# A change to a kernel

A Trainium2 kernel in Tile. Each change is traced through the code before it is run; then its result is given, and at the end why.

## The inputs

From the reference program:

~~~python
D_MODEL = 1024
BATCH = 1
SEQ = 512
DEPTH = 2
GRID_W = 64
CTX_LEN = 256
N_MIXERS = 2
N_RET_LAYERS = (DEPTH + 1) // 2
N_DIFF_LAYERS = DEPTH // 2
RET_HEADS = 4
RET_DK = D_MODEL // RET_HEADS
RET_DV = 2 * RET_DK
RET_CHUNK = 128
RET_IN = 2 * RET_HEADS * RET_DK + 3 * RET_HEADS * RET_DV
DIFF_HEADS = 8
DIFF_D = D_MODEL // (2 * DIFF_HEADS)
DIFF_Q_BLOCK = 128
FFN_HIDDEN = ((8 * D_MODEL // 3 + 127) // 128) * 128
CONV_W = 3
ROPE_BASE = 10000.0
EPS = 1e-6
kernel_name = "hybrid_retention_diffattn_dit"
_drawn_inputs = setup_inputs
def setup_inputs(seed: int = 0) -> dict:
    key = jax.random.key(seed)
    ks = jax.random.split(key, 24)
    f32 = jnp.float32
    nrm = lambda k, s, sc: jax.random.normal(k, s, f32) * sc
    base_logit = jnp.log(2.0 ** (5.0 + jnp.arange(RET_HEADS, dtype=f32)) - 1.0)
    return {
        "x": nrm(ks[0], (BATCH, SEQ, D_MODEL), 1.0),
        "c": nrm(ks[1], (BATCH, D_MODEL), 1.0),
        "ctx": nrm(ks[2], (BATCH, CTX_LEN, D_MODEL), 1.0),
        "c_ctx": nrm(ks[3], (D_MODEL,), 1.0),
        "ada_w": nrm(ks[4], (DEPTH, D_MODEL, 6 * D_MODEL), 0.5 * D_MODEL ** -0.5),
        "ada_b": nrm(ks[5], (DEPTH, 6 * D_MODEL), 0.02),
        "norm_g": 1.0 + nrm(ks[6], (DEPTH, 4, D_MODEL), 0.1),
        "ret_w_in": nrm(ks[7], (N_RET_LAYERS, D_MODEL, RET_IN), D_MODEL ** -0.5),
        "ret_w_out": nrm(ks[8], (N_RET_LAYERS, RET_HEADS * RET_DV, D_MODEL), (RET_HEADS * RET_DV) ** -0.5),
        "ret_decay_f": base_logit + nrm(ks[9], (N_RET_LAYERS, RET_HEADS), 0.05),
        "ret_decay_b": base_logit + nrm(ks[10], (N_RET_LAYERS, RET_HEADS), 0.05),
        "diff_w_in": nrm(ks[11], (N_DIFF_LAYERS, D_MODEL, 3 * D_MODEL), D_MODEL ** -0.5),
        "diff_w_out": nrm(ks[12], (N_DIFF_LAYERS, D_MODEL, D_MODEL), D_MODEL ** -0.5),
        "diff_lq1": nrm(ks[13], (N_DIFF_LAYERS, DIFF_D), 0.1),
        "diff_lk1": nrm(ks[14], (N_DIFF_LAYERS, DIFF_D), 0.1),
        "diff_lq2": nrm(ks[15], (N_DIFF_LAYERS, DIFF_D), 0.1),
        "diff_lk2": nrm(ks[16], (N_DIFF_LAYERS, DIFF_D), 0.1),
        "diff_subln": 1.0 + nrm(ks[17], (N_DIFF_LAYERS, 2 * DIFF_D), 0.1),
        "ffn_w_up": nrm(ks[18], (DEPTH, D_MODEL, 2 * FFN_HIDDEN), D_MODEL ** -0.5),
        "ffn_conv_w": nrm(ks[19], (DEPTH, CONV_W, FFN_HIDDEN), CONV_W ** -0.5),
        "ffn_conv_b": nrm(ks[20], (DEPTH, FFN_HIDDEN), 0.02),
        "ffn_w_down": nrm(ks[21], (DEPTH, FFN_HIDDEN, D_MODEL), FFN_HIDDEN ** -0.5),
    }
def setup_inputs(seed=0):
    import zlib
    import numpy as np
    out = dict(_drawn_inputs(seed))
    spreads = {}
    factors = {'diff_lq1': 4.972,
     'diff_lk1': 7.7,
     'diff_lq2': 4.893,
     'diff_lk2': 6.9,
     'ffn_conv_b': 7.842}
    for name, (base, spread) in spreads.items():
        noise = np.random.default_rng([zlib.crc32(name.encode()), seed]).standard_normal(out[name].shape)
        drawn = base * np.exp(spread * noise) if base else spread * noise
        out[name] = __import__('jax').numpy.asarray(drawn.astype(out[name].dtype))
    for name, factor in factors.items():
        out[name] = (out[name] * factor).astype(out[name].dtype)
    return out
~~~

## The kernel

This version passes the check below. Parts that the changes do not touch are left out, as marked.

~~~python
import math
from contextlib import ExitStack
import concourse.bass as bass
import concourse.tile as tile
from concourse import mybir
from concourse.masks import make_identity
from concourse._compat import with_exitstack
F32 = mybir.dt.float32
F32R = mybir.dt.float32r
BF16 = mybir.dt.bfloat16
AF = mybir.ActivationFunctionType
ALU = mybir.AluOpType
AX = mybir.AxisListType
PSUM = bass.MemoryType.PSUM
DRAM = bass.MemoryType.DRAM
P = 128
D = 1024
KT = 8
SEQ = 512
CTX = 256
NF = 22
EPS = 1e-6
AHEAD = 300
LAM_INIT = 0.8 - 0.6 * math.exp(-0.3)
@with_exitstack
def tile_hybrid_backbone(ctx: ExitStack, tc: tile.TileContext, A, out, dbg=None):
    nc = tc.nc
    ctx.enter_context(tc.manual_schedule(engines={mybir.EngineType.SP, mybir.EngineType.PE}))
    cst = ctx.enter_context(tc.tile_pool(name="cst", bufs=1))
    wp = ctx.enter_context(tc.tile_pool(name="wp", bufs=1))
    sp = ctx.enter_context(tc.tile_pool(name="sp", bufs=1))
    stp = ctx.enter_context(tc.tile_pool(name="stp", bufs=1))
    dr = ctx.enter_context(tc.tile_pool(name="dr", bufs=1, space=DRAM))
    def s2(dt=F32, shape=(P, 512), name="s2"):
        return sp.tile(list(shape), dt, tag="s2", name=name, bufs=48)
    def s6(dt=F32, shape=(P, 1536), name="s6"):
        return sp.tile(list(shape), dt, tag="s6", name=name, bufs=8)
    def t2(shape=(P, 512), dt=F32, name="t2"):
        return sp.tile(list(shape), dt, tag="t2", name=name, bufs=6)
    def st(w=8, name="st"):
        return stp.tile([P, w], F32, tag="st", name=name, bufs=24)
    def sub(o, a, b):
        nc.vector.tensor_tensor(out=o, in0=a, in1=b, op=ALU.subtract)
    def split(h, l, x, eng=None):
        nc.scalar.activation(out=h, in_=x, func=AF.Copy)
        (eng or nc.vector).tensor_tensor(out=l, in0=x, in1=h.bitcast(F32), op=ALU.subtract)
    def load_raw(src, big=False):
        raw = s6(name="wraw")[:, :1024] if big else wp.tile([P, 1024], F32, tag="wraw", name="wraw", bufs=3)
        nc.sync.dma_start(out=raw if len(src.shape) == 2 else raw.rearrange("p (a b) -> p a b", a=2), in_=src)
        return raw
    class W:
        def __init__(self, src, late=False, eng=None, big=False):
            raw = load_raw(src, big)
            with tc.high_priority(offset=AHEAD):
                self.make(raw, late, eng)
        def make(self, raw, late, eng):
            if late == "s6":
                self.n = 1024
                self.H, self.L = [s6(F32R, name="wlH")], [s6(F32R, name="wlL")]
                split(self.H[0][:, :1024], self.L[0][:, :1024], raw, eng)
            elif late:
                self.n = 512
                self.H = [s2(F32R, name="wlH") for _ in range(2)]
                self.L = [s2(F32R, name="wlL") for _ in range(2)]
                for i in range(2):
                    split(self.H[i], self.L[i], raw[:, i * 512 : i * 512 + 512], eng)
            else:
                self.n = 1024
                self.H = [wp.tile([P, 1024], F32R, tag="wH", name="wH", bufs=2)]
                self.L = [wp.tile([P, 1024], F32R, tag="wL", name="wL", bufs=2)]
                split(self.H[0], self.L[0], raw, eng)
        def __call__(self, c, n):
            i, o = divmod(c, self.n)
            return self.H[i][:, o : o + n], self.L[i][:, o : o + n]
    def mm3(ps, l, r, first, last):
        nc.tensor.matmul(ps, l[0], r[0], start=first, stop=False)
        nc.tensor.matmul(ps, l[0], r[1], start=False, stop=False)
        nc.tensor.matmul(ps, l[1], r[0], start=False, stop=last)
    ident = cst.tile([P, P], F32, name="ident")
    make_identity(nc, ident)
    ones = cst.tile([P, P], F32, name="ones")
    nc.vector.memset(ones, 1.0)
    onesr = cst.tile([P, P], F32R, name="onesr")
    nc.scalar.activation(out=onesr, in_=ones, func=AF.Copy)
    mhalf = cst.tile([P, 8], F32, name="mhalf")
    nc.vector.memset(mhalf, -0.5)
    mone = cst.tile([P, 1], F32, name="mone")
    nc.vector.memset(mone, -1.0)
    csil = cst.tile([P, KT, 2], F32, name="csil")
    nc.sync.dma_start(out=csil, in_=A["cT"])
    nc.scalar.activation(out=csil, in_=csil, func=AF.Silu)
    cs = cst.tile([P, KT, 4], F32R, name="cs")
    nc.scalar.activation(out=cs[:, :, 0:2], in_=csil, func=AF.Copy)
    sub(cs[:, :, 2:4], csil, cs[:, :, 0:2].bitcast(F32))
    sel = cst.tile([4, 2], F32, name="sel")
    adab = cst.tile([P, 2, 6, KT], F32, name="adab")
    gn = cst.tile([P, 2, 4, KT], F32, name="gn")
    cw = cst.tile([P, 2, NF, 4], F32, name="cw")
    adaF = cst.tile([P, 2, 2, 6, KT], F32, name="adaF")
    subg = cst.tile([P, 1], F32, name="subg")
    nlam = cst.tile([P, 1], F32, name="nlam")
    lg = cst.tile([P, 8], F32, name="lg")
    etile = cst.tile([P, 8], F32, name="etile")
    nc.vector.memset(etile, math.e)
    def rsq(dst, ss, n, w):
        nc.gpsimd.tensor_scalar(out=dst, in0=ss, scalar1=1.0 / n, scalar2=EPS, op0=ALU.mult, op1=ALU.add)
        nc.gpsimd.tensor_tensor(out=dst, in0=dst, in1=mhalf[:, :w], op=ALU.pow)
    def rstd_of(h0, h1):
        s = st()
        for i, hh in enumerate((h0, h1)):
            j = t2(dt=BF16, name="junk")
            nc.scalar.activation(out=j, in_=hh, func=AF.Square, scale=D ** -0.5, accum_out=s[:, i : i + 1])
        nc.gpsimd.tensor_scalar(out=s[:, 2:3], in0=s[:, 0:1], scalar1=s[:, 1:2], scalar2=EPS, op0=ALU.add, op1=ALU.add)
        nc.gpsimd.tensor_tensor(out=s[:, 3:4], in0=s[:, 2:3], in1=mhalf[:, 0:1], op=ALU.pow)
        return s[:, 3:4]
    yTd = dr.tile([16, P, 768], F32, name="yTd")
    h1d = dr.tile([768, D], F32, name="h1d")
    h2d = dr.tile([512, D], F32, name="h2d")
    h3d = dr.tile([512, D], F32, name="h3d")
    gd = dr.tile([8, 8, P], F32, name="gd")
    x_in, ctx_in = A["x"], A["ctx"]
    def tok_src(t):
        return x_in[t * P : (t + 1) * P, :] if t < 4 else ctx_in[(t - 4) * P : (t - 3) * P, :]
    def load_h(src):
        hs = [s2(name="hin"), s2(name="hin")]
        for i in range(2):
            nc.sync.dma_start(out=hs[i], in_=src[:, i * 512 : (i + 1) * 512])
        return hs
    def ada_unit(cb, layer, chunk, ft, vecs, idx):
        raw = load_raw(A["ada_rest"][idx])
        for n, v in enumerate(vecs):
            o = raw if n == len(vecs) - 1 else t2((P, 1024), BF16, name="adaj")
            nc.vector.tensor_tensor_reduce(
                out=o, in0=raw, in1=cb[:, v, :], scale=1.0, scalar=0.0, op0=ALU.mult, op1=ALU.add,
                accum_out=adaF[:, layer, v, chunk, ft : ft + 1])
    def ada_finish(layer, chunk, v):
        m = adaF[:, layer, v, chunk, :]
        b = adab[:, layer, chunk, :]
        nc.vector.tensor_tensor(out=m, in0=m, in1=b, op=ALU.add)
        if chunk in (1, 4):
            nc.vector.scalar_tensor_tensor(out=m, in0=m, scalar=1.0, in1=gn[:, layer, 0 if chunk == 1 else 2, :],
                                           op0=ALU.add, op1=ALU.mult)
        if chunk in (2, 5):
            nc.vector.tensor_tensor(out=m, in0=m, in1=gn[:, layer, 1 if chunk == 2 else 3, :], op=ALU.mult)
    def gate_row(psp, layer, chunk, v):
        i = layer * 4 + (0 if chunk == 2 else 2) + v
        ps = psp.tile([P, 512], F32, tag="b", name="psg")
        nc.tensor.transpose(ps[:8, :P], adaF[:, layer, v, chunk, :], ident)
        r = t2(name="grow")
        nc.scalar.activation(out=r[:8, :P], in_=ps[:8, :P], func=AF.Copy)
        nc.gpsimd.dma_start(out=gd[i], in_=r[:8, :P])
    def load_gate(layer, chunk, v):
        i = layer * 4 + (0 if chunk == 2 else 2) + v
        g = [s2(name="G"), s2(name="G")]
        row = gd[i].rearrange("a b -> (a b)")
        for n in range(2):
            nc.sync.dma_start(out=g[n], in_=row[n * 512 : (n + 1) * 512].partition_broadcast(P))
        return g
    class UT:
        def __init__(self):
            self.xH = [s2(F32R, name="uxH") for _ in range(KT)]
            self.xL = [s2(F32R, name="uxL") for _ in range(KT)]
            self.cH = self.cL = None
        def add_ctx(self):
            self.cH = [s2(F32R, (P, 2, 256), name="ucH") for _ in range(4)]
            self.cL = [s2(F32R, (P, 2, 256), name="ucL") for _ in range(4)]
        def part(self, p, k):
            if p == "c":
                return self.cH[k // 2][:, k % 2, :], self.cL[k // 2][:, k % 2, :]
            if isinstance(p, int) and p >= 4:
                o = slice((p - 4) * P, (p - 3) * P)
                return self.cH[k // 2][:, k % 2, o], self.cL[k // 2][:, k % 2, o]
            o = slice(p * P, (p + 1) * P) if isinstance(p, int) else {
                "x": slice(0, 512), "g0": slice(0, 256), "g1": slice(256, 512)}[p]
            return self.xH[k][:, o], self.xL[k][:, o]
    def scaled(hs, inplace=False):
        r = rstd_of(hs[0], hs[1])
        xn = hs if inplace else [s2(name="xn"), s2(name="xn")]
        for i in range(2):
            nc.vector.tensor_scalar(out=xn[i], in0=hs[i], scalar1=r, scalar2=None, op0=ALU.mult)
        return xn
    def to_u(ps, n, k, u, p, layer, sub_i, v):
        sh, sc = (0, 1) if sub_i == 0 else (3, 4)
        H, L = u.part(p, k)
        uf = t2((P, n), name="uf")
        a, b = adaF[:, layer, v, sc, k : k + 1], adaF[:, layer, v, sh, k : k + 1]
        if k % 2 == 0:
            nc.scalar.activation(out=uf, in_=ps, func=AF.Identity, scale=a, bias=b)
        else:
            nc.vector.tensor_scalar(out=uf, in0=ps, scalar1=a, scalar2=b, op0=ALU.mult, op1=ALU.add)
        split(H, L, uf)
    def norm_pair(psp, u, p, xn, layer, sub_i, tag="b"):
        for kp in range(4):
            ps = psp.tile([P, 2, 256], F32, tag=tag, name="pst")
            for kk in range(2):
                k = kp * 2 + kk
                for j in range(2):
                    nc.tensor.transpose(ps[:, kk, j * P : (j + 1) * P],
                                        xn[j][k // 4][:, (k % 4) * P : (k % 4 + 1) * P], ident)
            for kk in range(2):
                to_u(ps[:, kk, :], 256, kp * 2 + kk, u, p, layer, sub_i, 1 if p == "c" else 0)
    def proj_tok(psp, u, units, toks, evac, first=None):
        pss = [psp.tile([P, 512], F32, tag="b", name="psa") for _ in toks]
        for n, src in enumerate(units):
            w = first if n == 0 and first else W(src)
            for kk in range(2):
                k = n * 2 + kk
                for i, t in enumerate(toks):
                    mm3(pss[i], u.part(t, k), w(kk * 512, 512), k == 0, k == KT - 1)
        for i, t in enumerate(toks):
            evac(t, pss[i])
    def feat(u, w, ps, p):
        for k in range(KT):
            mm3(ps, w(k * P, P), u.part(p, k), k == 0, k == KT - 1)
    def finish_a(ps, G, hp):
        r = rstd_of(ps[0], ps[1])
        tmp = []
        for i in range(2):
            tmp.append(t2(name="ft"))
            nc.vector.tensor_tensor(out=tmp[i], in0=ps[i], in1=G[i], op=ALU.mult)
        hn = [s2(name="hn"), s2(name="hn")]
        for i in range(2):
            nc.vector.scalar_tensor_tensor(out=hn[i], in0=tmp[i], scalar=r, in1=hp[i], op0=ALU.mult, op1=ALU.add)
        return hn
    def store(dst, hn):
        for i in range(2):
            nc.sync.dma_start(out=dst[:, i * 512 : (i + 1) * 512], in_=hn[i])
    class FFNUp:
        def __init__(self, psp, u, layer, withc, between):
            self.psp, self.u, self.layer, self.withc, self.between = psp, u, layer, withc, between
            self.hx, self.hc, self.w, self.ps = [], [], {}, {}
        def weights(self, f, gv, late):
            if (f, gv) not in self.w:
                self.w[f, gv] = W(A["up"][self.layer, 2 * f + gv], late)
            return self.w[f, gv]
        def run(self, f, gv, p, late=False):
            for _ in self.steps(f, gv, p, late):
                pass
        def steps(self, f, gv, p, late=False):
            w = self.weights(f, gv, late)
            key = (f, gv, "c" if p == "c" else "x")
            if key not in self.ps:
                self.ps[key] = self.psp.tile([P, 512], F32, tag="b", name="psf")
            o = {"x": slice(0, 512), "g0": slice(0, 256), "g1": slice(256, 512), "c": slice(0, 256)}[p]
            for k in range(KT):
                mm3(self.ps[key][:, o], w(k * P, P), self.u.part(p, k), k == 0, k == KT - 1)
                yield
        def conv(self, f, p):
            layer = self.layer
            if p == "x":
                if f % 3 == 0:
                    self.xt = s6(shape=(P, 3, 512), name="hTx")
                self.hx.append(self.xt[:, f % 3, :])
                dst, n = self.hx[f], 512
            else:
                if f % 2 == 0:
                    self.ct = s2(shape=(P, 2, 256), name="hTc")
                self.hc.append(self.ct[:, f % 2, :])
                dst, n = self.hc[f], 256
            g, v = self.ps.pop((f, 0, p)), self.ps.pop((f, 1, p))
# ... lines 261 to 269 left out
        def rest(self, f0):
            parts = ("x", "c") if self.withc else ("x",)
            for f in range(f0, NF):
                for gv in range(2):
                    for p in parts:
                        self.run(f, gv, p)
                    self.between()
                for p in parts:
                    self.conv(f, p)
    def lhs_x(src):
        def at(k):
            x = src(k)
            H, L = s2(F32R, name="lxH"), s2(F32R, name="lxL")
            with tc.high_priority(offset=AHEAD):
                split(H, L, x)
            return lambda t: (H[:, t * P : (t + 1) * P], L[:, t * P : (t + 1) * P])
        return at
    def lhs_c(src):
        def at(k):
            x = src(k)
            HL = s2(F32R, (P, 2, 256), name="lcHL")
            with tc.high_priority(offset=AHEAD):
                split(HL[:, 0, :], HL[:, 1, :], x)
            return lambda t: (HL[:, 0, (t - 4) * P : (t - 3) * P], HL[:, 1, (t - 4) * P : (t - 3) * P])
        return at
    l0 = tc.tile_pool(name="l0", bufs=1)
    l0p = l0.__enter__()
    psA = tc.tile_pool(name="psA", bufs=8, space=PSUM)
    psp = psA.__enter__()
    bank = lambda name, shape=(P, 512): psp.tile(list(shape), F32, tag="b", name=name)
    U = UT()
    win = A["ret_in"]
    wada = {}
    RAW = (0, 1)
    def ada_mm(k):
        ps = bank("psada")
        n = 2 if k in RAW else 4
        for kh in range(2):
            w = wada.pop((k, kh))
            for q in range(4):
                first, last = kh == 0 and q == 0, kh == 1 and q == 3
                if k in RAW:
                    nc.tensor.matmul(ps[:2, :256], csil[:, kh * 4 + q, :], w[:, q * 256 : q * 256 + 256], start=first, stop=last)
                    continue
                H, L = w(q * 256, 256)
# ... lines 315 to 320 left out
    def ada_fin(k, row):
        pf = bank("psadaf")
        for s in range(2):
            n = 2 if k in RAW else 4
            nc.tensor.matmul(pf[:, 2 * s : 2 * s + 2], row[:n, s * P : (s + 1) * P], sel[:n, :], start=True, stop=True)
        for s in range(2):
            nc.vector.tensor_scalar(out=adaF[:, 0, :, s, k], in0=pf[:, 2 * s : 2 * s + 2],
                                    scalar1=adab[:, 0, s, k : k + 1], scalar2=None, op0=ALU.add)
        nc.vector.tensor_scalar(out=adaF[:, 0, :, 1, k], in0=adaF[:, 0, :, 1, k], scalar1=1.0,
                                scalar2=gn[:, 0, 0, k : k + 1], op0=ALU.add, op1=ALU.mult)
    def ada_w(k):
        for kh in range(2):
            if k in RAW:
                wada[k, kh] = load_raw(A["ada0"][k * 2 + kh], True)
                continue
            wada[k, kh] = W(A["ada0"][k * 2 + kh], late=k % 2 == 1, eng=nc.gpsimd if 2 * k + kh in (5, 9, 13, 4, 6, 0) else None, big=True)
    def scale_in(hs):
        r = rstd_of(hs[0], hs[1])
        for i in range(2):
            nc.vector.tensor_scalar(out=hs[i], in0=hs[i], scalar1=r, scalar2=None, op0=ALU.mult)
    def xpose_x(k):
        ps = bank("pst")
        for t in range(4):
            nc.tensor.transpose(ps[:, t * P : (t + 1) * P], xs[t][k // 4][:, (k % 4) * P : (k % 4 + 1) * P], ident)
        return ps
    def warm(n):
        ps = bank("warm")
        for _ in range(n):
            nc.tensor.matmul(ps[:, :P], ones, ones, start=True, stop=True)
    warm(13)
    ada_w(0)
    xs = [load_h(tok_src(t)) for t in range(4)]
    for dst, src in ((sel, "sel"), (adab, "adab"), (gn, "gn")):
        nc.sync.dma_start(out=dst, in_=A[src])
    for t in range(4):
        scale_in(xs[t])
    rows_, gw = {}, {}
    def u_of(k, between=lambda: None):
        ps = xpose_x(k)
        between()
        ada_fin(k, rows_.pop(k))
        to_u(ps, 512, k, U, "x", 0, 0, 0)
    rows_[0] = ada_mm(0)
    ada_w(1)
    gw[0] = W(win[0], late=True)
    warm(2)
    u_of(0)
# ... lines 368 to 370 left out
    def gate_x(k, t):
        mm3(gpx[t], U.part(t, k), gw[k // 2]((k % 2) * 512, 512), k == 0, k == KT - 1)
    for k in range(KT):
        if k % 2 == 1 and k < 7:
            gw[k // 2 + 1] = W(win[k // 2 + 1], late=True)
        if k + 3 < KT:
            ada_w(k + 3)
# ... lines 378 to 391 left out
    def silu_to(t, ps):
        gates[t] = s2(name="gate")
        nc.scalar.activation(out=gates[t], in_=ps, func=AF.Silu)
    for t in range(4):
        silu_to(t, gpx[t])
    def first_ctx():
        U.add_ctx()
        norm_pair(psp, U, "c", xs[4:6], 0, 0)
    def first_gate_ctx():
        for t in (4, 5):
            ps = bank("psa")
            for k in range(KT):
                mm3(ps, U.part(t, k), gw[k // 2]((k % 2) * 512, 512), k == 0, k == KT - 1)
            silu_to(t, ps)
    cb = l0p.tile([P, 2, 1024], F32, name="cb")
    rcos = l0p.tile([P, 512], F32, name="rcos")
    rsin = l0p.tile([P, 512], F32, name="rsin")
    def constants():
# ... lines 410 to 421 left out
        nc.vector.tensor_reduce(out=ls[:, 0:2], in_=lj[:, :128].rearrange("p (a b) -> p a b", a=2), axis=AX.X, op=ALU.add)
        nc.gpsimd.tensor_tensor(out=ls[:, 2:4], in0=etile[:, 0:2], in1=ls[:, 0:2], op=ALU.pow)
        nc.vector.tensor_tensor(out=ls[:, 4:5], in0=ls[:, 3:4], in1=ls[:, 2:3], op=ALU.subtract)
        nc.vector.tensor_scalar(out=nlam, in0=ls[:, 4:5], scalar1=-LAM_INIT, scalar2=None, op0=ALU.add)
# ... lines 426 to 429 left out
        nc.vector.tensor_tensor(out=z, in0=nd, in1=dec, op=ALU.min)
        nc.gpsimd.tensor_tensor(out=z, in0=etile, in1=z, op=ALU.pow)
        nc.vector.tensor_scalar(out=z2, in0=z, scalar1=2.0, scalar2=None, op0=ALU.add)
        nc.vector.reciprocal(out=z2, in_=z2)
# ... lines 434 to 449 left out
    def ada_next(n=1):
        for _ in range(n):
            i = ada_at[0]
            if i >= len(ada_list):
                return
            ada_at[0] += 1
            layer, c, f, vecs = ada_list[i]
            ada_unit(cb, layer, c, f, vecs, i)
            if f == KT - 1:
                for v in vecs:
                    ada_finish(layer, c, v)
                    if c in (2, 5):
                        grows.append((layer, c, v))
    def flush_rows(psp):
        while grows:
            gate_row(psp, *grows.pop(0))
    def y_out(h, yg):
        for fp in range(2):
# ... lines 468 to 474 left out
            for f in range(2):
                nc.gpsimd.dma_start(out=yTd[h * 4 + 2 * fp + f, :, 512:768], in_=o[:, f, :])
        for f in range(4):
            ps = bank("psy")
# ... lines 479 to 481 left out
            nc.scalar.activation(out=o, in_=ps, func=AF.Copy)
            nc.gpsimd.dma_start(out=yTd[h * 4 + f, :, 0:512], in_=o)
    prev_y = None
    for h in range(4):
        w0 = h * 16
        qk = []
        for qi in range(2):
            px = [bank("psqx") for _ in range(2)]
            pc = bank("psqc", (P, 2, 256))
            for c in range(2):
                w = qw.pop(0) if qw else W(win[w0 + 4 + 2 * qi + c])
                feat(U, w, px[c], "x")
                if h == 0 and qi == 0 and c == 0:
                    first_ctx()
                    qw.append(W(win[5]))
                    constants()
                    first_gate_ctx()
                feat(U, w, pc[:, c, :], "c")
                if prev_y is not None and c == 0:
                    y_out(h - 1, prev_y)
                    prev_y = None
            hl = []
            for c in range(2):
# ... lines 505 to 508 left out
                H, L = s2(F32R, name="qxH"), s2(F32R, name="qxL")
                split(H, L, a)
                hl.append((H, L))
            cH, cL = s2(F32R, (P, 2, 256), name="qcH"), s2(F32R, (P, 2, 256), name="qcL")
            nc.scalar.activation(out=cH, in_=pc, func=AF.Copy)
            sub(cL, pc, cH.bitcast(F32))
            qk.append((hl, cH, cL))
            if h > 0 and qi == 1:
                gfirst = W(win[w0])
            ada_next(2)
        (qx, qcH, qcL), (kx, kcH, kcL) = qk
        Ms = []
        for d in range(2):
            M = l0p.tile([P, 768], F32, tag=f"M{d}", name=f"M{d}")
            nc.sync.dma_start(out=M, in_=A["dtab"][d])
            nc.scalar.activation(out=M, in_=M, func=AF.Exp, scale=lg[:, 4 * d + h : 4 * d + h + 1])
            if d == 0:
                nc.gpsimd.affine_select(out=M[:, :P], in_=M[:, :P], compare_op=ALU.is_ge, fill=0.0, base=0,
                                        pattern=[[1, P]], channel_multiplier=-1)
            else:
                nc.gpsimd.affine_select(out=M[:, 640:], in_=M[:, 640:], compare_op=ALU.is_ge, fill=0.0, base=0,
                                        pattern=[[-1, P]], channel_multiplier=1)
            Ms.append(M)
        if h > 0:
            gates = {}
# ... lines 534 to 546 left out
        def put(d, key, ps, i0, n, m0):
            pi, o = offs[d][key]
            H, L = pk[d][2 * pi][:, o : o + n], pk[d][2 * pi + 1][:, o : o + n]
            tmp = t2(name="ptmp")
            nc.vector.scalar_tensor_tensor(out=tmp[:, :n], in0=ps[:, i0 : i0 + n], scalar=1.0 / 16.0,
                                           in1=Ms[d][:, m0 : m0 + n], op0=ALU.mult, op1=ALU.mult)
            split(H, L, tmp[:, :n])
            blk[d][key] = (H, L, i0)
# ... lines 555 to 572 left out
        V = {}
        def split_v(t, ps):
            H, L = s2(F32R, name="vH"), s2(F32R, name="vL")
            nc.scalar.activation(out=H, in_=ps, func=AF.Copy)
            sub(L, ps, H.bitcast(F32))
            V[t] = (H, L)
        proj_tok(psp, U, [win[w0 + 8 + i] for i in range(4)], (4, 5, 0, 1, 2, 3), split_v)
        ada_next(3)
        def retain(d, i, gate):
# ... lines 582 to 588 left out
            ps = bank("pso")
            for n, (key, j) in enumerate(terms):
                H, L, i0 = blk[d][key]
                o = ii * P - i0
                mm3(ps, (H[:, o : o + P], L[:, o : o + P]), V[j], n == 0, n == len(terms) - 1)
            s = st()
            junk = t2(dt=BF16, name="junk")
# ... lines 596 to 608 left out
    def load_y(lo, hi):
        def at(k):
            y = s2(name="yin")
            nc.sync.dma_start(out=y[:, : hi - lo], in_=yTd[k, :, lo:hi])
            return y[:, : hi - lo]
        return at
    rows = lambda a, t: a[t * P : (t + 1) * P, :]
    def sublayer_out(nk, unit, lx, lc, chunk, prev, dst_x, dst_c, layer, sub_i, hook, pre):
        G = load_gate(0, chunk, 0)
        pss, hp = {}, []
        def run(t, k, w, lt):
            for n in range(2):
                mm3(pss[t][n], lt(t), w(n * 512, 512), k == 0, k == nk - 1)
        for k in range(nk - 2):
# ... lines 623 to 629 left out
            if k >= nk - 6:
                hp.append(load_h(prev(len(hp))))
        last = [(k, W(unit(k), "s6" if k == nk - 1 else False), lx(k)) for k in (nk - 2, nk - 1)]
        Gc = load_gate(0, chunk, 1)
        wcs, lcs = [], {}
        def ahead(k):
            for j in range(min(k + 3, nk - 1) + 1):
                if j not in lcs:
                    lcs[j] = lc(j)
                if j == len(wcs) and j <= k + 2:
                    wcs.append(W(unit(j), "s6" if j % 2 == 0 else False))
        ahead(0)
        for t in range(4):
            for k, w, lt in last:
# ... lines 644 to 647 left out
        def fin(t):
            hs[t] = finish_a(pss[t], G, hp[t])
        def sc(t):
            xn[t] = scaled(hs[t], t < 4)
        def tr(g):
            norm_pair(psp, u, f"g{g}", [xn[2 * g], xn[2 * g + 1]], layer, sub_i)
        fin(0)
        fin(1)
        def keep(t):
            store(dst_x(t), hs[t])
# ... lines 658 to 662 left out
        for k in range(nk):
            ahead(k)
            if k in side:
                side[k]()
# ... lines 667 to 676 left out
        def ctx_part():
            if dst_c is not None:
                for t in (4, 5):
                    store(dst_c(t), hs[t])
            u.add_ctx()
            norm_pair(psp, u, "c", [xn[4], xn[5]], layer, sub_i)
        return u, ctx_part, first
    up0 = {}
    def pre_up():
        return [W(A["up"][0, i], True) for i in range(2)]
    u, ctx_part, first = sublayer_out(
        16, lambda k: A["ret_out"][k], lhs_x(load_y(0, 512)), lhs_c(load_y(512, 768)), 2, tok_src,
        lambda t: rows(h1d, t), lambda t: rows(h1d, t), 0, 1, lambda: y_out(3, prev_y), pre_up)
    flush_rows(psp)
    F = FFNUp(psp, u, 0, True, ada_next)
# ... lines 692 to 705 left out
    F.rest(2)
    ada_next(len(ada_list))
    din = A["diff_in"]
    def pre_in():
        return [W(din[i], True) for i in (2, 3)]
    u, ctx_part, first = sublayer_out(
        NF, lambda k: A["down"][0, k], lhs_x(lambda k: F.hx[k]), lhs_c(lambda k: F.hc[k]), 5, lambda t: rows(h1d, t),
        lambda t: rows(h2d, t), None, 1, 0, lambda: flush_rows(psp), pre_in)
    if dbg is not None:
        nc.gpsimd.dma_start(out=dbg["h1"], in_=h1d)
        nc.gpsimd.dma_start(out=dbg["h2"], in_=h2d)
    U = u
    lo, hi = slice(0, 64), slice(64, 128)
    l0.__exit__(None, None, None)
    l1 = tc.tile_pool(name="l1", bufs=1, reuse_waits="tile")
    l1p = l1.__enter__()
    x2 = lambda name, shape=(P, 512): l1p.tile(list(shape), F32R, tag="x2", name=name, bufs=7)
    dcos = l1p.tile([P, 512], F32, name="dcos")
    dsin = l1p.tile([P, 512], F32, name="dsin")
    nc.gpsimd.dma_start(out=dcos, in_=A["rope1"][0])
    nc.gpsimd.dma_start(out=dsin, in_=A["rope1"][1])
    soon = lambda: tc.high_priority(offset=AHEAD)
    def rope(ps, eng=None, add=None):
        r, s = t2(name="dr"), t2(name="ds")
        with soon():
            nc.vector.stream_shuffle(s, ps, mask=[(i + 16) % 32 for i in range(32)])
            nc.vector.tensor_tensor(out=r, in0=ps, in1=dcos, op=ALU.mult)
        (eng or nc.vector).tensor_tensor(out=s, in0=s, in1=dsin, op=ALU.mult)
        (add or nc.vector).tensor_tensor(out=r, in0=r, in1=s, op=ALU.add)
        return r
    class QK:
        pass
    def q_split(o, px, eng=None, add=None):
        q = rope(px, eng, add)
        o.q1, o.q2 = (x2("q1"), s2(F32R, name="ql1")), (x2("q2"), s2(F32R, name="ql2"))
        for (H, L), a in ((o.q1, lo), (o.q2, hi)):
            for b in (lo, hi):
                nc.scalar.activation(out=H[b, :], in_=q[a, :], func=AF.Copy, scale=0.125)
            for b in (lo, hi):
                nc.vector.scalar_tensor_tensor(out=L[b, :], in0=q[a, :], scalar=0.125, in1=H[a, :].bitcast(F32),
                                               op0=ALU.mult, op1=ALU.subtract)
    def k_split(o, px, eng=None, add=None):
        kr = rope(px, eng, add)
        o.k1, o.k2 = s2(F32R, name="k1"), s2(F32R, name="k2")
        for dst, a, b in ((o.k1, lo, hi), (o.k2, hi, lo)):
            nc.scalar.activation(out=dst[a, :], in_=kr[a, :], func=AF.Copy)
            sub(dst[b, :], kr[a, :], dst[a, :].bitcast(F32))
    def kc_split(o, pc):
        o.kc = s2(F32R, (P, 2, 256), name="kc")
        for i, a, b in ((0, lo, hi), (1, hi, lo)):
            nc.scalar.activation(out=o.kc[a, i, :], in_=pc[a, :256], func=AF.Copy)
            sub(o.kc[b, i, :], pc[a, :256], o.kc[a, i, :].bitcast(F32))
# ... lines 758 to 764 left out
    v0 = [bank("psv", (P, 2, 256)) for _ in range(3)]
    wv = [W(din[i]) for i in range(2)]
    def v_tiles(ps, wv, tp):
        for k in range(KT):
            w = wv[k // 4]((k % 4) * 256, 256)
            for j in range(2):
                mm3(ps[:, j, :], U.part(2 * tp + j, k), w, k == 0 and j == 0, k == KT - 1 and j == 1)
                yield
    def v_split(ps):
        H, L = s2(F32R, (P, 2, 256), name="dvH"), s2(F32R, (P, 2, 256), name="dvL")
        nc.scalar.activation(out=H, in_=ps, func=AF.Copy)
        sub(L, ps, H.bitcast(F32))
        return H, L
    vs = {0: []}
    k0c = bank("pskc")
    for tp in range(2):
        for _ in v_tiles(v0[tp], wv, tp):
            pass
        vs[0].append(v_split(v0[tp]))
    feat(U, first[1], k0c[:, :256], "c")
    kc_split(qks[0], k0c)
    for _ in v_tiles(v0[2], wv, 2):
        pass
    vs[0].append(v_split(v0[2]))
    psA.__exit__(None, None, None)
    psB = tc.tile_pool(name="psB", bufs=1, space=PSUM, reuse_waits="tile")
    psp = psB.__enter__()
    NB = {"b": 2, "pt": 2, "po": 1, "s3": 1}
    class Banks:
        def tile(self, shape, dt, tag, name):
            return psp.tile(list(shape), dt, tag=tag, name=name, bufs=NB[tag])
    pb = Banks()
    bt = lambda tag, name, shape=(P, 512): pb.tile(shape, F32, tag, name)
    def feat_steps(w, ps, p):
        for k in range(KT):
            mm3(ps, w(k * P, P), U.part(p, k), k == 0, k == KT - 1)
            yield
            if p == "x":
                yield
    def qk_steps(hd):
        o = qks[hd] = QK()
        wi = (hd // 2) * 6 + 2 + (hd % 2) * 2
        w = W(din[wi], eng=getattr(nc, 'gpsimd'))
        ps = bt("b", "psq")
        prio = lambda: tc.high_priority(offset=0 if hd < 7 else 0)
        yield from feat_steps(w, ps, "x")
        with prio():
            q_split(o, ps, *((getattr(nc, 'gpsimd'), getattr(nc, 'gpsimd')) if hd < 7 else ()))
        w = W(din[wi + 1], eng=getattr(nc, 'vector'))
        ps = bt("b", "psk")
        yield from feat_steps(w, ps, "x")
        with prio():
            k_split(o, ps, *((getattr(nc, 'vector'), getattr(nc, 'gpsimd')) if hd < 7 else ()))
        ps = bt("b", "pskc")
        yield from feat_steps(w, ps[:, :256], "c")
        with soon():
            kc_split(o, ps)
    def v_steps(pair, tps=(0, 1, 2)):
        wv = [W(din[pair * 6 + n], eng=getattr(nc, 'gpsimd')) for n in range(2)]
        vs.setdefault(pair, [])
        for tp in tps:
            ps = bt("b", "psv", (P, 2, 256))
            yield from v_tiles(ps, wv, tp)
            with soon():
                vs[pair].append(v_split(ps))
    yT = {}
    yd = dr.tile([4, P, 512], F32, name="yd")
    lts = {}
    def lt_of(g, k):
        if (g, k) not in lts:
            o = slice(g * 256, g * 256 + 256)
            if k < 4:
                y = s2(shape=(P, 256), name="yin")
                nc.sync.dma_start(out=y, in_=yd[k, :, o])
            else:
                y = yT[k, g] if k >= 6 else yT[k][:, o]
            HL = s2(F32R, (P, 2, 256), name="lxHL")
            with tc.high_priority(offset=AHEAD):
                split(HL[:, 0, :], HL[:, 1, :], y)
            lts[g, k] = lambda t: (HL[:, 0, (t % 2) * P : (t % 2 + 1) * P], HL[:, 1, (t % 2) * P : (t % 2 + 1) * P])
        return lts[g, k]
    dout = A["diff_out"]
    pair = lambda kp, n: dout[2 * kp : 2 * kp + 2, :, n * 512 : n * 512 + 512].rearrange("k p c -> p k c")
    up = lambda i: A["up"][1, i]
    wsrc = iter([(pair(kp, n), False) for n in (0, 1, 1) for kp in range(3)] + [(dout[6], True), (dout[7], True)]
                + [(up(0), "s6"), (pair(0, 0), False), (up(1), "s6"), (pair(1, 0), False), (pair(2, 0), False), (up(2), True),
                (dout[6], False), (dout[7], False), (up(3), True), (up(4), False), (up(5), False)])
    wahead = []
    nw = [0]
    def ahead(n=1):
        while len(wahead) < n:
            src = next(wsrc, None)
            if src is None:
                return
            nw[0] += 1
            wahead.append(W(*src, eng=nc.gpsimd if nw[0] in (6, 19, 15, 1, 2, 10, 14, 3, 12, 7, 13) else None))
    def nextw():
        ahead(2)
        return wahead.pop(0)
    def part(outs, then=None):
        g = outs[0][0] // 2
        for kp in range(3):
            w = nextw()
            for kk in range(2):
                k = 2 * kp + kk
                while k >= 4 and k not in yT:
                    yield
                lt = lt_of(g, k)
                if k + 3 < 4:
                    lt_of(g, k + 3)
                if then is not None:
                    lt_of(then, k)
                if kp == 2:
                    continue
                for t, ps in outs:
                    mm3(ps, lt(t), w(kk * 512, 512), k == 0, k == 5)
                    yield
                    yield
        for t, ps in outs:
            for kk in range(2):
                mm3(ps, lt_of(g, 4 + kk)(t), w(kk * 512, 512), False, kk == 1)
                yield
                yield
    acc = {}
    def evac(t, n, ps):
        acc[t, n] = s2(name="acc")
        with tc.high_priority(offset=20):
            nc.scalar.activation(out=acc[t, n], in_=ps, func=AF.Copy)
    def tile_end(t, w, pss):
        for n in range(2):
            for k in (6, 7):
                mm3(pss[n], lt_of(t // 2, k)(t), w[k - 6](n * 512, 512), k == 6, k == 7)
                yield
                yield
            with tc.high_priority(offset=AHEAD):
                nc.vector.tensor_tensor(out=acc[t, n], in0=pss[n], in1=acc[t, n], op=ALU.add)
    hs, xn, hp, G = {}, {}, {}, []
    def filler():
        for hd in range(1, 8):
            for i, _ in enumerate(qk_steps(hd)):
                if hd == 7 and i in (20, 24, 28):
                    lt_of(0, i // 4 - 5)
                if hd == 7 and i == 30:
                    ahead()
                yield
            if hd % 2 == 1 and hd < 7:
                yield from v_steps(hd // 2 + 1, (0, 1, 2) if hd < 5 else V3)
        if len(V3) < 3:
            yield from v_steps(3, tuple(i for i in range(3) if i not in V3))
        yield 24
        for tiles, n, then in (((0, 1), 0, None), ((0, 1), 1, 1), ((2, 3), 1, None)):
            outs = [(t, bt("b", "pso")) for t in tiles]
            yield from part(outs, then)
            for t, ps in outs:
                evac(t, n, ps)
            yield -1
        yield 32
        w = [nextw(), nextw()]
        for t in (0, 1):
            yield from tile_end(t, w, [bt("b", "pse") for _ in range(2)])
            with tc.high_priority(offset=300):
                hs[t] = finish_a([acc[t, 0], acc[t, 1]], G, hp[t])
        s3t = bt("s3", "pso", (P, 1536))
        outs = [(t, s3t[:, (t - 2) * 512 : (t - 1) * 512]) for t in (2, 3)]
        F.w[early[0]] = nextw()
        for i, _ in enumerate(part(outs)):
            if i == 7:
                F.w[early[1]] = nextw()
            if i in (10, 10 + 4):
                t = (i - 10) // 4
                store(rows(h3d, t), hs[t])
                with tc.high_priority(offset=300):
                    xn[t] = scaled(hs[t])
            yield
        for t, ps in outs:
            evac(t, 0, ps)
        F.w[early[2]] = nextw()
        hp.update({t: load_h(rows(h2d, t)) for t in (2, 3)})
        with tc.high_priority(offset=300):
            norm_pair(pb, u1, "g0", [xn[0], xn[1]], 1, 1, "pt")
        yield
        for f, gv in early[:3]:
            yield from F.steps(f, gv, "g0")
    fl = filler()
    held = [0]
    slot = [0]
    def fill(n):
        for _ in range(n):
            if held[0] > slot[0]:
                return
            held[0] = next(fl, None) or 0
            if held[0] < 0:
                return
    class Head:
        def __init__(self, hd):
            self.hd, self.qk, self.sums = hd, qks[hd], st(name="sums")
            self.E, self.pt, self.po = {}, {}, None
        def scores(self, qt):
            o = self.qk
            qs = slice(qt * P, qt * P + P)
            S = bt("s3", "s3", (P, 1536))
            parts = [(o.q1, o.k1[:, :], 0, 512), (o.q1, o.kc[:, 0, :], 512, 256), (o.q2, o.k2[:, :256], 768, 256),
                     (o.q2, o.k2[:, 256:], 1024, 256), (o.q2, o.kc[:, 1, :], 1280, 256)]
            for (qh, ql), kd, c, n in parts:
                nc.tensor.matmul(S[:, c : c + n], qh[:, qs], kd, start=True, stop=False)
                nc.tensor.matmul(S[:, c : c + n], ql[:, qs], kd, start=False, stop=True)
            with soon():
                nm = st(name="nm")
                nc.vector.tensor_reduce(out=nm[:, 0:2], in_=S.rearrange("p (a b) -> p a b", a=2), axis=AX.X,
                                        op=ALU.max, negate=True)
                E = self.E[qt] = s6(shape=(P, 2, 768), name="E")
                for a in range(2):
                    acc = self.sums[:, qt : qt + 1] if a == 0 else nm[:, 2:3]
                    nc.scalar.activation(out=E[:, a, :], in_=S[:, a * 768 : a * 768 + 768], func=AF.Exp,
                                         bias=nm[:, a : a + 1], accum_out=acc)
                nc.gpsimd.tensor_tensor(out=nm[:, 3:4], in0=nm[:, 2:3], in1=mone, op=ALU.pow)
                nc.gpsimd.tensor_scalar(out=nm[:, 4:5], in0=nm[:, 3:4], scalar1=self.sums[:, qt : qt + 1], scalar2=nlam,
                                        op0=ALU.mult, op1=ALU.mult)
                nc.vector.scalar_tensor_tensor(out=E[:, 0, :], in0=E[:, 1, :], scalar=nm[:, 4:5], in1=E[:, 0, :],
                                               op0=ALU.mult, op1=ALU.add)
        def xpose(self, qt):
            if qt % 2 == 0:
                self.pt[qt // 2] = (s6(F32R, (P, 6, 256), name="PTH"), s6(F32R, (P, 6, 256), name="PTL"))
            PH, PL = self.pt[qt // 2]
            E = self.E.pop(qt)
            for j0, nj in ((0, 4), (4, 2)):
# ... lines 991 to 993 left out
                o = (slice(None), slice(j0, j0 + nj), slice((qt % 2) * P, (qt % 2) * P + P))
                with soon():
                    nc.scalar.activation(out=PH[o], in_=pt[:, :nj, :], func=AF.Copy)
                    sub(PL[o], pt[:, :nj, :], PH[o].bitcast(F32))
        def values(self, pq):
            ends = self.hd >= 6
            if pq == 0 or ends:
                self.po = bt("po", "psot")
            PH, PL = self.pt.pop(pq)
            vc = slice((self.hd % 2) * P, (self.hd % 2) * P + P)
            c0 = 0 if ends else pq * 256
            for j in range(6):
                vh, vl = vs[self.hd // 2][j // 2]
                mm3(self.po[:, c0 : c0 + 256], (vh[:, j % 2, vc], vl[:, j % 2, vc]),
                    (PH[:, j, :], PL[:, j, :]), j == 0, j == 5)
            if pq == 1 or ends:
                self.n = 256 if ends else 512
                self.q0 = 2 * pq if ends else 0
                self.o = s2(name="oT")
                nc.scalar.activation(out=self.o[:, : self.n], in_=self.po[:, : self.n], func=AF.Copy)
                self.sq = t2(name="sq")
                nc.scalar.activation(out=self.sq[:, : self.n], in_=self.po[:, : self.n], func=AF.Square, scale=P ** -0.5)
        def norm_a(self):
            m = self.n // P
            sums = self.sums[:, self.q0 : self.q0 + m]
            pn = bt("po", "psn")
            for i in range(m):
                nc.tensor.matmul(pn[:, i : i + 1], self.sq[:, i * P : i * P + P], ones[:, 0:1], start=True, stop=True)
            r = st(16, name="rr")
            nc.gpsimd.tensor_tensor(out=r[:, 0:m], in0=sums, in1=sums, op=ALU.mult)
            nc.vector.scalar_tensor_tensor(out=r[:, 4 : 4 + m], in0=r[:, 0:m], scalar=EPS, in1=pn[:, 0:m],
                                           op0=ALU.mult, op1=ALU.add)
            nc.gpsimd.tensor_tensor(out=r[:, 8 : 8 + m], in0=r[:, 4 : 4 + m], in1=mhalf[:, :m], op=ALU.pow)
            self.dg = [s2(F32R, (P, 4, P), name=n) for n in ("dgH", "dgL")]
            for i in range(m):
                H, L = (x[:, i, :] for x in self.dg)
                f = r[:, 8 + i : 9 + i]
                nc.scalar.activation(out=H, in_=ident, func=AF.Copy, scale=f)
                nc.vector.scalar_tensor_tensor(out=L, in0=ident, scalar=f, in1=H.bitcast(F32), op0=ALU.mult, op1=ALU.subtract)
        def norm_b(self):
            n = self.n
            pr = bt("po", "psr")
            for i, x in enumerate(self.dg):
                nc.tensor.matmul(pr[:, :n], onesr, x.rearrange("p a b -> p (a b)")[:, :n], start=i == 0, stop=i == 1)
            y = s2(name="yT", shape=(P, n))
            nc.vector.scalar_tensor_tensor(out=y, in0=self.o[:, :n], scalar=subg, in1=pr[:, :n], op0=ALU.mult, op1=ALU.mult)
            yT[(self.hd, self.q0 // 2) if n == 256 else self.hd] = y
            if self.hd < 4:
                nc.gpsimd.dma_start(out=yd[self.hd], in_=y)
    seq = [(h, t) for h in range(6) for t in range(4)] + [(h, 2 * g + t) for g in range(2) for h in (6, 7) for t in range(2)]
    na = {4 * h + 6: h for h in range(6)} | {28: 6, 30: 7, 32: 6, 34: 7}
    nb = {4 * h + 10: h for h in range(4)} | {23: 4, 27: 5, 29: 6, 31: 7, 33: 6, 35: 7}
    early = [(f, gv) for f in range(3) for gv in range(2)]
    u1 = UT()
    class Rotation:
        def __init__(self):
            self.n = 0
        def tile(self, shape, dt, tag, name):
            i, self.n = self.n, self.n + 1
            if i < 3 or i >= 6 and i % 6 in (2, 3):
                j = i if i < 3 else i % 6 - 2
                if j == 0:
                    self.s3 = bt("s3", name, (P, 1536))
                return self.s3[:, j * 512 : (j + 1) * 512]
            return bt("po" if i == 3 else "b" if i % 6 in (4, 5) else "pt", name)
    F = FFNUp(Rotation(), u1, 1, False, lambda: None)
    V3 = (0, 1, 2)
    FILLS = [(4, 5, 7)] * 24 + [
        (2, 6, 4), (7, 9, 2), (7, 6, 3), (5, 3, 5), (2, 5, 3), (6, 1, 4),
        (6, 2, 6), (7, 3, 1), (5, 3, 6), (4, 8, 4), (7, 6, 5), (5, 6, 6)]
    heads = {}
    fill(22)
    for s in range(32 + 4):
        slot[0] = s
        if s < 32:
            hd, qt = seq[s]
            if hd not in heads:
                while hd not in qks or not hasattr(qks[hd], "kc"):
                    fill(1)
                heads[hd] = Head(hd)
            heads[hd].scores(qt)
        if s == 29:
            G += load_gate(1, 2, 0)
        if s == 30:
            hp.update({t: load_h(rows(h2d, t)) for t in (0, 1)})
        if s in nb:
            with tc.high_priority(offset=300):
                heads[nb[s]].norm_b()
            if nb[s] >= 4:
                lt_of(int(s >= 33), nb[s])
        n1, n2, n3 = FILLS[s]
        fill(n1)
        if s in na:
            with tc.high_priority(offset=300):
                heads[na[s]].norm_a()
        if 1 <= s <= 32:
            hd, qt = seq[s - 1]
            heads[hd].xpose(qt)
        fill(n2)
        if s % 2 == 1 and 3 <= s <= 33:
            hd, qt = seq[s - 2]
            while hd // 2 not in vs or len(vs[hd // 2]) < 3:
                fill(1)
            heads[hd].values(qt // 2)
        fill(n3)
    for _ in fl:
        pass
    w = [nextw(), nextw()]
    for t in (2, 3):
        pss = [bt("b" if t == 2 else "pt", "pse") for _ in range(2)]
        for _ in tile_end(t, w, pss):
            pass
    for i in range(3, 6):
        F.w[early[i]] = nextw()
    for t in (2, 3):
        hs[t] = finish_a([acc[t, 0], acc[t, 1]], G, hp[t])
    for t in (2, 3):
# ... lines 1111 to 1116 left out
    for f, gv in early:
        F.run(f, gv, "g1")
        if (f, gv) == (1, 0):
            F.conv(0, "x")
        elif gv == 1 and f > 0:
            F.conv(f, "x")
    F.rest(3)
    G = load_gate(1, 5, 0)
# ... lines 1125 to 1139 left out
    hp = {t: load_h(rows(h3d, t)) for t in range(4)}
    keep = [(k, W(A["down"][1, k], True), lx(k)) for k in range(NF - late, NF)]
    for t in (2, 0, 1, 3):
        for n in range(2):
# ... lines 1144 to 1149 left out
def _layout(inp):
# ... lines 1151 to 1166 left out
    def tok_units(w, cols, nk):
        n = len(cols) if not isinstance(cols, slice) else cols.stop - cols.start
        return [u for u in w[:, cols].reshape(8 // nk, nk, 128, n).transpose(0, 2, 1, 3).reshape(8 // nk, 128, 1024)]
    def feat_unit(w, cols):
        return w[:, cols].reshape(8, 128, 128).transpose(1, 0, 2).reshape(128, 1024)
# ... lines 1172 to 1215 left out
def kernel(**inputs):
    import numpy as _np
    import concourse.bacc as _bacc
    from concourse.bass_utils import run_bass_kernel_spmd as _run
    lay = _layout(inputs)
    nc = _bacc.Bacc("TRN2", target_bir_lowering=False, num_devices=1)
    arrays, aps = {}, {}
    for name, a in lay.items():
        a = _np.ascontiguousarray(a)
        arrays[f"in_{name}_dram"] = a
        aps[name] = nc.dram_tensor(f"in_{name}_dram", a.shape, mybir.dt.from_np(a.dtype), kind="ExternalInput").ap()
    out = nc.dram_tensor("out_0_dram", (SEQ, D), F32, kind="ExternalOutput").ap()
    with tile.TileContext(nc, schedule_with_timeline_sim=True) as tc:
        tile_hybrid_backbone(tc, aps, out)
    r = _run(nc, [arrays], core_ids=[0])
    return r.results[0]["out_0_dram"].reshape(1, SEQ, D)
~~~

## The check

Each version is built for the chip and then run in the instruction-level simulator with its race detector on. The run must end, and the outputs must be finite and agree with the reference within bounds. A version can fail by a data race, a semaphore race, a deadlock, NaN or inf, wrong values, a read of memory that it has not written, or a refusal by the build. The simulator fills memory that was never written with NaN and refuses most reads of bytes that still belong to an earlier tile. Tile gives a tile its slot at its first write; tiles of one tag take their slots in the order in which the code first writes them, while other ready work may be reordered; a deadlock over slots is found when the kernel is built. The race detector takes semaphore waits and drains, with what follows from them, as order. Queue order serves between TensorE's matmuls and transposes, except in the row-tile case below; on another engine it does not order a compute instruction's write after an earlier compute instruction's read, whatever the distance. It also counts as data races, when nothing orders them, two engines on one PSUM bank and 32-partition quadrant, reads included; two matmuls from different row tiles of one tiling mode into one bank and quadrant; and two Pool instructions in which different Q7 cores both read or both write the same 16 partitions, the cores being counted from each operand's start partition. A wait on an engine's compute instruction covers its earlier compute instructions. Most reads of SBUF or PSUM bytes last written under another tensor's name are refused, padding included.

## Change 1, to the kernel above

~~~diff
--- before.py
+++ after.py
@@ -819,8 +819,11 @@
         yield from feat_steps(w, ps[:, :256], "c")
         with soon():
             kc_split(o, ps)
+    wv3 = []
     def v_steps(pair, tps=(0, 1, 2)):
-        wv = [W(din[pair * 6 + n], eng=getattr(nc, 'gpsimd')) for n in range(2)]
+        if pair == 3 and not wv3:
+            wv3.extend(W(din[pair * 6 + n], True) for n in range(2))
+        wv = wv3 if pair == 3 else [W(din[pair * 6 + n], eng=getattr(nc, 'gpsimd')) for n in range(2)]
         vs.setdefault(pair, [])
         for tp in tps:
             ps = bt("b", "psv", (P, 2, 256))
@@ -850,14 +853,12 @@
                 + [(up(0), "s6"), (pair(0, 0), False), (up(1), "s6"), (pair(1, 0), False), (pair(2, 0), False), (up(2), True),
                 (dout[6], False), (dout[7], False), (up(3), True), (up(4), False), (up(5), False)])
     wahead = []
-    nw = [0]
     def ahead(n=1):
         while len(wahead) < n:
             src = next(wsrc, None)
             if src is None:
                 return
-            nw[0] += 1
-            wahead.append(W(*src, eng=nc.gpsimd if nw[0] in (6, 19, 15, 1, 2, 10, 14, 3, 12, 7, 13) else None))
+            wahead.append(W(*src))
     def nextw():
         ahead(2)
         return wahead.pop(0)
@@ -888,7 +889,7 @@
     acc = {}
     def evac(t, n, ps):
         acc[t, n] = s2(name="acc")
-        with tc.high_priority(offset=20):
+        with tc.high_priority(offset=AHEAD):
             nc.scalar.activation(out=acc[t, n], in_=ps, func=AF.Copy)
     def tile_end(t, w, pss):
         for n in range(2):
@@ -1057,7 +1058,7 @@
                 return self.s3[:, j * 512 : (j + 1) * 512]
             return bt("po" if i == 3 else "b" if i % 6 in (4, 5) else "pt", name)
     F = FFNUp(Rotation(), u1, 1, False, lambda: None)
-    V3 = (0, 1, 2)
+    V3 = (0, 1)
     FILLS = [(4, 5, 7)] * 24 + [
         (2, 6, 4), (7, 9, 2), (7, 6, 3), (5, 3, 5), (2, 5, 3), (6, 1, 4),
         (6, 2, 6), (7, 3, 1), (5, 3, 6), (4, 8, 4), (7, 6, 5), (5, 6, 6)]
~~~

### Trace

1. The hunks, in order.
 - `v_steps`: the weights of pair 3 become `W(din[..], True)`, made once into `wv3`. They leave tags `wH`/`wL` (2 slots each in `wp`) for tag `s2` (48 slots), with splits on ScalarE and VectorE.
 - `ahead`: the counter `nw` and the choice of GpSimd go; every `W(*src)` subtracts on VectorE.
 - `evac`: the priority offset goes from 20 to `AHEAD` = 300.
 - `V3`: `(0, 1, 2)` becomes `(0, 1)`, so token pair 2 of V pair 3 is projected after head 7.

2. Do the new weight shapes and indices fit? With `late=True`, `self.n = 512`, two H and two L tiles of [128, 512]. `v_tiles` asks for columns 0, 256, 512, 768 of width 256; `divmod(c, 512)` gives (0,0), (0,256), (1,0), (1,256). All stay inside a tile. `raw` is 1024 columns, and `split` writes both halves under the new names before any matmul reads them. The generator in `wv3.extend` is consumed at once with the argument `pair`. Indexing closes.

3. Is V pair 3 complete when it is used? `if len(V3) < 3` runs `v_steps(3, (2,))`; `wv3` is non-empty then, so the same tiles are read. `values` of head 6 at s = 27 waits by `len(vs[hd // 2]) < 3`, and the later tp precedes `yield 24`, so `fill` cannot be held below 27. `vs[3]` is appended in order 0, 1, 2. This closes.

4. `ahead` and `evac`. VectorE may do the SBUF subtract that GpSimd did, with the same F32 and F32R operands. `nw` has no other printed use. The evac write keeps its dependence on the matmuls; only its priority moves. No access is added by either.

5. How much of tag `s2` is occupied when `wv3` is first written? The position must be counted. One `qk_steps` yields 16 + 16 + 8 = 40 times; a V pair yields 3 x 16 = 48. Cumulative: head 1 40, V1 88, head 2 128, head 3 168, V2 216, head 4 256, head 5 296. Calls made: 22 + 16 per slot, so 294 before s = 17. No `while` forces extra calls: head 5, for instance, needs call 297 by s = 20, when 342 are done. At s = 17 `fill(4)` makes calls 295 to 298; call 297 runs `kc_split` of head 5, then enters `v_steps(3, ...)`, builds both W's and issues the first V matmul.

6. Tiles of `s2` whose last reader is later in the code at that point:
 - `U`: xH 8, xL 8, cH 4, cL 4 = 24, read by heads 6 and 7.
 - head 4: ql1, ql2, k1, k2, kc = 5, read by `scores` at s = 18, 19.
 - head 5: ql1, ql2, k1, k2 = 4, plus its kc = 5.
 - `vs[1]`: 6. Head 3's second `values` is at s = 17 (`seq[15]` = (3, 3)), after `fill(n1)` and `fill(n2)`.
 - `vs[2]`: 6, for heads 4 and 5.
 - head 2: `oT` (s = 13) and `dgH`, `dgL` (s = 14), read by `norm_b` at `nb[18]` = 2: 3.
 The sum is 24 + 5 + 5 + 6 + 6 + 3 = 49. Before head 5's kc it is 48, which is every slot. The outputs `yT` of heads 0 and 1 are already stored and do not count.

7. That sum exceeds 48 in the earlier kernel as well, which did build; this needs resolving. There, kc of head 5 waits for a slot, but nothing on TensorE needs it until head 5's scores at s = 20. The V matmuls of pair 3 took their weights from `wH`/`wL` and so did not wait on `s2`. TensorE went on to `values(1)` of head 3 at s = 17, `vs[1]` released six slots, and kc was written. The first V output came at call 313, in s = 18. So the 49th tile was a delay, not a cycle.

8. The same point after the change. `wlH`, `wlH`, `wlL`, `wlL` of `din[18]`, then four more for `din[19]`, need `s2` slots after head 5's kc. Zero are free. The first V matmul, `mm3(ps[:, j, :], U.part(2 * tp + j, k), w, ...)` at tp = 0, k = 0, reads `wv3[0]`'s H and L, so it waits for these slots.

9. Can any slot come free without that matmul? Each of the 48 holders needs a TensorE instruction later in the code: `U` needs head 6 and 7 projections, or V itself; heads 4 and 5 need later scores; `vs[1]` needs `values` after `fill(n2)` of s = 17; `vs[2]` later values; `dgH`/`dgL` the `psr` matmuls at s = 18; `oT` is read with `psr`. The kernel opens with `tc.manual_schedule(engines={... SP, ... PE})`, which keeps TensorE's instructions in code order. The Trainium skill's TensorE page also has matmuls starting and completing in program order, with only weight loads pulled ahead. So the V matmul waits for `wlH`, `wlH` for a release, and that release for matmuls queued behind the V matmul.

10. Could priority break the ring? `tc.high_priority(offset=AHEAD)` around `self.make` may favour the splits, but they find no slot; placing them before kc still leaves 48 holders. First writes of a tag stay in code order anyway. ScalarE, VectorE and GpSimd reordering frees none of the 48, since each release includes a TensorE read or its result.

11. Remaining places. `scores` and `xpose` are partly left out; unseen `s2` tiles there could only add to the count. The eight weight tiles also stay live until the last V step, after head 7, which adds further pressure but comes later.

12. Weighed: indices, values order, engines and the evac priority all close. The slot cycle on `s2` at s = 17 is met with TensorE in code order, and it is found while building. The one reservation is whether `manual_schedule` really fixes TensorE's order, since a free order could run head 3's `values` first. The forecast is a deadlock over slots.

Verdict before the run: it deadlocks (chance of passing: 11 in 100).

### Result

The version deadlocked.

~~~text
DeadlockException: Deadlock detected!
Tile wraw_14365 (needed by I-14366, InstDMACopy from kernel.py::49) is waiting for a slot of tag 'wraw' (without tag= or offset=, a tile's tag is its name) of pool 'wp' (bufs=3); all of that tag's slots are held by wraw_13781, wraw_13791, wraw_14260.
Tile kc_13776 (needed by I-13777, InstActivation from kernel.py::756) is waiting for a slot of tag 's2' of pool 'sp' (bufs=48); all of that tag's slots are held by dgH_13511, dgL_13512, dvH_12318, dvH_12402, dvH_12508, dvH_13098, dvH_13201, dvH_13307, dvL_12319, dvL_12403, dvL_12509, dvL_13099, dvL_13202, dvL_13308, k1_13489, k1_13726, k2_13490, k2_13727, kc_13551, oT_13442, ql1_13380, ql1_13646, ql2_13382, ql2_13648, ucH_11769, ucH_11770, ucH_11771, ucH_11772, ucL_11773, ucL_11774, ucL_11775, ucL_11776, uxH_10953, uxH_10954, uxH_10955, uxH_10956, uxH_10957, uxH_10958, uxH_10959, uxH_10960, ux [cut]
Tile wH_14262 (needed by I-14264, InstActivation from kernel.py::45) is waiting for a slot of tag 'wH' (without tag= or offset=, a tile's tag is its name) of pool 'wp' (bufs=2); all of that tag's slots are held by wH_14020, wH_14122.
If the tiles on a line above must be live at the same time, raise bufs= for their tag or give some of them another tag.
  line 1229, in kernel: with tile.TileContext(nc, schedule_with_timeline_sim=True) as tc:
~~~

## Trying a fix

Steps 5 to 9 found it. `kc_13776` waits on the 48 `s2` slots; the printed holders include `dgH_13511`, `oT_13442` and `dvH_12318`, before the cut. Waiting longer cannot seat eight persistent weights, so pair 3 needs `wH`/`wL`, remade per `v_steps` call.

~~~diff
--- before.py
+++ after.py
@@ -820,9 +820,6 @@
         with soon():
             kc_split(o, ps)
-    wv3 = []
     def v_steps(pair, tps=(0, 1, 2)):
-        if pair == 3 and not wv3:
-            wv3.extend(W(din[pair * 6 + n], True) for n in range(2))
-        wv = wv3 if pair == 3 else [W(din[pair * 6 + n], eng=getattr(nc, 'gpsimd')) for n in range(2)]
+        wv = [W(din[pair * 6 + n], eng=None if pair == 3 else nc.gpsimd) for n in range(2)]
         vs.setdefault(pair, [])
         for tp in tps:
~~~

V matmuls no longer wait on `s2`, so head 3's `values` releases `vs[1]` and `kc` proceeds. Head 6 now starts 16 calls earlier: `s2` demand reaches 48 at its `kc` and 49 at head 3's `yT`, and passes 48 again at head 7, but queued `psr` matmuls or scores release slots. After head 7, `ahead()` holds one `wH`; the second V weight reuses the first's slot after k = 3. Left-out `s2` tiles remain the risk. Chance of passing: 82 in 100.

The patched version passed the check.

The run confirms that with pair 3's weights in `wH`/`wL` the build finds no deadlock and the outputs agree; the patched version was not run on a chip. The forecast's "V matmuls no longer wait on `s2`" is too broad: it holds for those queued before head 3's `values`. The next token pair's `psv` needs a `b` bank, and `pskc` keeps one of the two until `kc_split` has its `s2` slot. The patch cures the fault. It gives up `wv3`: the weights are loaded and split again after head 7. No run tested the kept hunks (`ahead`, `evac`, `V3`) alone. The second load could probably stay late, since U's x tiles are free by then.

## Why change 1 failed

The rule is that a tag's tiles are first written in code order and a slot frees after its last reader. It comes from Tile's slot allocation; TensorE's code order, fixed by `manual_schedule`, closes the cycle. Before the change the same `kc` could merely wait, because V's weights were in `wH`/`wL` and no V matmul queued before head 3's `values` needed a new `s2` slot.

On a chip. The build stops while the instructions are being ordered, so no program exists and nothing reaches a chip.

The trace in hindsight. Steps 6, 8 and 9 decided it, and they hold. Step 6's sum agrees with the message: 40 names are printed before the cut, and the eight `uxL` make up the 48. Step 5's call numbers also recount: 22 + 16 × 17 = 294 before s = 17, and head 5 ends at 296. Step 7 explains why the earlier kernel survived the same sum; the patched version, with V's weights off `s2` again, passed, which agrees with it, though no run shows the order of releases. Step 7 is false in one point: TensorE needs `kc` written before head 5's scores at s = 20. The second V tile, at call 313 in s = 18, needs a `b` bank, and `b` has two: one is held by the first `psv`, whose `dvH` comes after `kc` in `s2`, the other by `pskc` until `kc_split` is done. Head 3's `values` at s = 17 comes before that, so the step's conclusion stands. The result settles step 12's reservation about `manual_schedule`: had TensorE run head 3's `values` first, six slots would have come free. Step 11 is false in one point: `scores` is printed whole, and only lines 991 to 993, in `xpose`, are left out; nothing rested on it.

To carry over. When a change moves weight tiles into a shared slot tag while one engine's order is fixed, count the holders of that tag at the first write, and check whether enough holders have their last readers on that engine before the first use of the new tiles.
